# Normalized token-mixing block followed by a product-key expert layer

A Trainium2 kernel in Tile, and a series of changes to it. Each change is traced through the code, then its result is given.

Weights stream from HBM through `Stream`: SyncE loads `raw` tiles (4 slots), ScalarE rounds them to `hi` and GpSimd or VectorE forms `lo` (5 slots each). TensorE then sums three F32R products per block into six one-bank psA tiles. Top-k, gate building and row gathering are Python generators that `work` advances between weight blocks, and `later` queues the follow-up steps of a bank. The expert_u loop computes 128 blocks of activations into a_lo and a_hi, and gate_tokens brings the gates in. After psA closes, eight y banks accumulate the expert_v product and the residual, and the final normalization writes the output. `tc.manual_schedule()` keeps each engine in code order, and Tile places the semaphores and slot waits.

## The inputs

The reference program's inputs, by name, type and shape:

~~~text
x: float32 [1, 256, 2048]
norm1_g: float32 [2048]
w_in: float32 [2048, 7168]
b_gate: float32 [4096]
pool_scale: float32 [1024]
w_pool: float32 [4, 256, 512]
ln_v_g: float32 [1024]
ln_v_b: float32 [1024]
w_s: float32 [8, 128, 128]
b_s: float32 [8, 128]
w_gproj: float32 [1024, 2048]
w_out: float32 [2048, 2048]
norm2_g: float32 [2048]
w_q: float32 [2048, 2048]
sub_keys: float32 [8, 2, 128, 128]
expert_u: float32 [16384, 2048]
expert_v: float32 [16384, 2048]
final_g: float32 [2048]
~~~

## The kernel

This version passes the check below.

~~~python
from contextlib import ExitStack
import concourse.bass as bass
import concourse.tile as tile
from concourse import mybir
from concourse.masks import make_identity
from concourse._compat import with_exitstack
F32 = mybir.dt.float32
F32R = mybir.dt.float32r
F16 = mybir.dt.float16
U32 = mybir.dt.uint32
AF = mybir.ActivationFunctionType
ALU = mybir.AluOpType
AX = mybir.AxisListType
PSUM = bass.MemoryType.PSUM
P = 128
D = 2048
KC = D // P
T = 256
TB = T // P
NH = 8
TOPK = 16
NK = 128
EPS = 1e-6
WINDOWS = (2, 4, 8, 16)
NEG = -3.0e38
GSCALE = 1024.0
GP = 1024
HG = 512
RAW_BUFS = 4
BUFS = 5
AHEAD = 4
A_LO = 72
WARM = 10
NG = 32
GSTEP = 1.2
SHARE = (2, 3)
USHARE = (1, 2)
TK_CREDIT = 0.65
ND = T - NG
REP = P // NG
GATHER_LAG = 5
CREDIT = 0.5
X1_AT = 24
class Stream:
    def __init__(self, nc, raw, hi, lo):
        self.nc = nc
        self.pools = (raw, hi, lo)
        self.src = []
        self.split_it = []
        self.raw = {}
        self.parts = {}
        self.ld = self.sp = self.at = 0
        self.ahead = AHEAD
        self.share = (0, 1)
        self.before = {}
    def add(self, ap, split=True):
        self.src.append(ap)
        self.split_it.append(split)
    def load(self):
        i = self.ld
        if i in self.before:
            self.before.pop(i)()
        t = self.pools[0].tile([P, GP], F32, name="raw")
        src = self.src[i]
        if i == 0:
            for f in range(2):
                self.nc.sync.dma_start(t[:, f * HG:(f + 1) * HG], src[:, f * HG:(f + 1) * HG])
        else:
            self.nc.sync.dma_start(t if len(src.shape) == 2 else t.rearrange("p (k t) -> p k t", k=8), src)
        self.raw[i] = t
        self.ld += 1
    def split(self):
        i, f = divmod(self.sp, 2)
        if self.ld <= i:
            self.load()
        t = self.raw[i][:, f * HG:(f + 1) * HG]
        if f:
            self.raw.pop(i)
        if self.split_it[i]:
            h = self.pools[1].tile([P, HG], F32R, name="hi")
            l = self.pools[2].tile([P, HG], F32R, name="lo")
            self.nc.scalar.copy(h, t)
            eng = self.nc.gpsimd if self.sp % self.share[1] < self.share[0] else self.nc.vector
            eng.tensor_sub(l, t, h.bitcast(F32))
            self.parts[self.sp] = (h, l)
        else:
            self.parts[self.sp] = t
        self.sp += 1
    def next(self):
        n = len(self.src)
        while self.sp < min(2 * n, self.at + 1 + self.ahead):
            self.split()
        while self.ld < min(n, (self.sp + 1) // 2 + RAW_BUFS - 1):
            self.load()
        r = self.parts.pop(self.at)
        self.at += 1
        return r
@with_exitstack
def block_kernel(ctx: ExitStack, tc: tile.TileContext,
                 xT, norm1, w_v, w_in, b_gate, pool_scale, w_pool, ln_g, ln_b, w_sT, b_s,
                 w_gproj, w_out, norm2, w_q, keysT, exp_u, exp_rows, exp_v, final_g, out):
    nc = tc.nc
    V = nc.vector
    S = nc.scalar
    ctx.enter_context(tc.manual_schedule())
    def pool(stack, name, bufs=1, **kw):
        return stack.enter_context(tc.tile_pool(name=name, bufs=bufs, reuse_waits="tile", **kw))
    x1_dram = nc.dram_tensor("x1_scratch", (4, 8, P, P), F32, kind="Internal").ap()
    const = pool(ctx, "const")
    hp = pool(ctx, "hp")
    rawp = pool(ctx, "rawp", RAW_BUFS)
    hip = pool(ctx, "hip", BUFS)
    lop = pool(ctx, "lop", BUFS)
    ps_stack = ExitStack()
    psA = pool(ps_stack, "psA", 6, space=PSUM)
    st = Stream(nc, rawp, hip, lop)
    for nb in range(2):
        for kq in range(8):
            st.add(w_v[nb, kq])
    for n in range(16):
        for half in range(2):
            st.add(w_in[n, half])
    for m in range(16):
        for half in range(2):
            st.add(w_in[16 + m, half])
        for half in range(2):
            st.add(w_in[32 + m, half])
        if m % 4 == 0:
            st.add(w_pool[m // 4])
        st.add(w_gproj[m])
    for w in (w_out, w_q):
        for m in range(16):
            for half in range(2):
                st.add(w[m, half])
    for i in range(NK):
        for half in range(2):
            st.add(exp_u[i, half])
    for i in range(NK):
        if i == X1_AT:
            for c in range(4):
                st.add(x1_dram[c].rearrange("k p t -> p k t"), split=False)
        for half in (1, 0):
            st.add(exp_v[i * P:(i + 1) * P, half * GP:(half + 1) * GP])
    def bank():
        return psA.tile([P, 512], F32, name="acc")
    epst = const.tile([P, 1], F32, name="epst")
    V.memset(epst, EPS)
    warm = const.tile([P, 1], F32, name="warm")
    S.activation(warm, epst, AF.Gelu_apprx_tanh)
    with tc.tile_pool(name="wz", bufs=1, side="right") as wzp:
        wz = wzp.tile([P, 512], F16, name="wz")
        V.memset(wz, 0.0)
        wp = bank()
        for _ in range(WARM):
            nc.tensor.matmul(wp, wz[:, 0:P], wz, start=True, stop=True)
    hhl = hp.tile([P, KC, 2, T], F32R, name="hhl")
    hhi, hlo = hhl[:, :, 0], hhl[:, :, 1]
    iota = const.tile([P, NK], F16, name="iota")
    nc.gpsimd.iota(iota, pattern=[[1, NK]], base=0, channel_multiplier=0,
                   allow_small_or_imprecise_dtypes=True)
    rstd2 = const.tile([P, T], F32, name="rstd2")
    side = []
    late = []
    timed = []
    credit = [0.0]
    def work(us=CREDIT):
        for item in list(late):
            item[0] -= 1
            if item[0] <= 0:
                late.remove(item)
                item[1]()
        for item in list(timed):
            item[0] -= 1
            if item[0] <= 0:
                try:
                    item[0] = next(item[1])
                except StopIteration:
                    timed.remove(item)
        credit[0] += us
        while side and credit[0] > 0:
            try:
                credit[0] -= next(side[0])
            except StopIteration:
                side.pop(0)
        if not side:
            credit[0] = min(credit[0], 0.0)
    def later(fn, n=1):
        late.append([n, fn])
    def drain():
        while side or late or timed:
            work(10.0)
    def split(src, m, hi, lo, scale=None):
        if scale is None:
            S.copy(hi[:, m], src)
            V.tensor_sub(lo[:, m], src, hi[:, m].bitcast(F32))
        else:
            S.activation(hi[:, m], src, AF.Copy, scale=scale)
            V.scalar_tensor_tensor(lo[:, m], src, scale, hi[:, m].bitcast(F32),
                                   op0=ALU.mult, op1=ALU.subtract)
    def mm3(ps, whi, wlo, ahi, alo, first, last):
        nc.tensor.matmul(ps, whi, ahi, start=first, stop=False)
        nc.tensor.matmul(ps, whi, alo, start=False, stop=False)
        nc.tensor.matmul(ps, wlo, ahi, start=False, stop=last)
    def mm3a(ps, ahi, alo, whi, wlo, first, last):
        nc.tensor.matmul(ps, ahi, whi, start=first, stop=False)
        nc.tensor.matmul(ps, ahi, wlo, start=False, stop=False)
        nc.tensor.matmul(ps, alo, whi, start=False, stop=last)
    def run_b(ps, ahi, alo, blocks, us=CREDIT):
        for k0 in range(0, blocks, 4):
            whi, wlo = st.next()
            for b in range(4):
                k = k0 + b
                w = slice(b * P, (b + 1) * P)
                mm3(ps, whi[:, w], wlo[:, w], ahi[:, k], alo[:, k], k == 0, k == blocks - 1)
            work(us)
    mix_stack = ExitStack()
    mix = pool(mix_stack, "mix")
    one1 = mix.tile([1, 2], F32, name="one1")
    nc.gpsimd.memset(one1, 1.0)
    ones = mix.tile([P, P], F32, name="ones")
    nc.gpsimd.memset(ones, 1.0 / D)
    vecs = mix.tile([P, 16 + 16 + 32 + 8], F32, name="vecs")
    g1, g2, bg, psc = vecs[:, 0:16], vecs[:, 16:32], vecs[:, 32:64], vecs[:, 64:72]
    nc.sync.dma_start(g1, norm1)
    xt = mix.tile([P, KC, T], F32, name="xt")
    def load_x(c):
        nc.sync.dma_start(xt[:, 2 * c:2 * c + 2], xT[:, 2 * c:2 * c + 2])
    for c in range(8):
        st.before[c] = lambda c=c: load_x(c)
    rstd = mix.tile([P, T], F32, name="rstd")
    yhi = mix.tile([P, 8, T], F32R, name="yhi")
    ylo = mix.tile([P, 8, T], F32R, name="ylo")
    phi = mix.tile([P, 8, T], F32R, name="phi")
    plo = mix.tile([P, 8, T], F32R, name="plo")
    def mean_square(acc, dst):
        ms = bank()
        nc.tensor.matmul(ms[:, :T], ones, acc, start=True, stop=True)
        S.activation(dst, ms[:, :T], AF.Sqrt, bias=epst)
        V.reciprocal(dst, dst)
    sgu_stack = ExitStack()
    sgu = pool(sgu_stack, "sgu")
    sgt = pool(sgu_stack, "sgt", 2)
    vln = sgu.tile([P, TB, 1024], F32, name="vln")
    lngb = sgu.tile([P, 2, 1024], F32, name="lngb")
    wsT = sgu.tile([P, NH, P], F32, name="wsT")
    bsr = sgu.tile([P, NH, P], F32, name="bsr")
    inv = sgu.tile([P, 4, TOPK], F32, name="inv")
    accq = sgu.tile([P, T], F32, name="accq")
    rs = sgu.tile([P, TB], F32, name="rs")
    def squares(k):
        if k == 0:
            S.activation(accq, xt[:, k], AF.Square)
        else:
            sq = sgt.tile([P, T], F32, name="sq")
            S.activation(sq, xt[:, k], AF.Square)
            V.tensor_add(accq, accq, sq)
    def setup():
        for dst, src in ((vecs[:, 16:32], norm2), (bg, b_gate), (psc, pool_scale),
                         (lngb[:, 0], ln_g.to_broadcast([P, 1024])),
                         (lngb[:, 1], ln_b.to_broadcast([P, 1024])), (wsT, w_sT),
                         (bsr, b_s.to_broadcast([P, 1024]).rearrange("p (h t) -> p h t", h=NH))):
            nc.sync.dma_start(dst, src)
        pos = sgt.tile([P, TOPK], F32, name="pos")
        nc.gpsimd.iota(pos, pattern=[[1, TOPK]], base=1, channel_multiplier=0,
                       allow_small_or_imprecise_dtypes=True)
        for g, w in enumerate(WINDOWS):
            V.tensor_scalar(inv[:, g], pos, float(w), None, op0=ALU.min)
        V.reciprocal(inv, inv)
        nc.gpsimd.affine_select(wsT, wsT, pattern=[[0, NH], [1, P]], compare_op=ALU.is_ge,
                                fill=0.0, base=0, channel_multiplier=-1)
    st.load()
    for m in range(2):
        split(xt[:, m], m, hhi, hlo, scale=g1[:, m:m + 1])
    vacc = []
    for nb in range(2):
        st.ahead = AHEAD if nb else 1
        acc = [bank() for _ in range(TB)]
        vacc.append(acc)
        for kq in range(8):
            for k in (2 * kq, 2 * kq + 1):
                whi, wlo = st.next()
                if nb == 0 and k + 2 < KC:
                    split(xt[:, k + 2], k + 2, hhi, hlo, scale=g1[:, k + 2:k + 3])
                for tb in range(TB):
                    ts = slice(tb * P, (tb + 1) * P)
                    mm3a(acc[tb], hhi[:, k, ts], hlo[:, k, ts], whi, wlo, k == 0, k == KC - 1)
            if nb == 0 and kq == 7:
                setup()
            if nb == 1:
                if kq < 4:
                    for k in range(4 * kq, 4 * kq + 4):
                        squares(k)
                elif kq == 5:
                    mean_square(accq, rstd)
                elif kq == 7:
                    pt = bank()
                    for tb in range(TB):
                        nc.tensor.matmul(pt[:, 2 * tb:2 * tb + 2], rstd[0:1, tb * P:(tb + 1) * P], one1,
                                         start=True, stop=True)
                    V.tensor_copy(rs, pt[:, 0:4:2])
    for nb in range(2):
        for tb in range(TB):
            S.activation(vln[:, tb, nb * 512:(nb + 1) * 512], vacc[nb][tb], AF.Gelu_apprx_tanh,
                         scale=rs[:, tb:tb + 1])
    def layer_norm():
        mvs, sds = [], []
        for tb in range(TB):
            stats = sgt.tile([P, 2, 6], F32, name="stats")
            for nb in range(2):
                V.bn_stats(stats[:, nb], vln[:, tb, nb * 512:(nb + 1) * 512])
                yield 0.6
            mv = sgt.tile([P, 2], F32, name="mv")
            V.bn_aggr(mv, stats)
            mvs.append(mv)
        for tb in range(TB):
            sd = sgt.tile([P, 1], F32, name="sd")
            S.activation(sd, mvs[tb][:, 1:2], AF.Sqrt, bias=epst)
            sds.append(sd)
        yield 0.3
        for tb in range(TB):
            V.reciprocal(sds[tb], sds[tb])
            V.tensor_scalar(vln[:, tb], vln[:, tb], mvs[tb][:, 0:1], sds[tb], op0=ALU.subtract, op1=ALU.mult)
            yield 0.8
            nc.gpsimd.tensor_mul(vln[:, tb], vln[:, tb], lngb[:, 0])
            nc.gpsimd.tensor_add(vln[:, tb], vln[:, tb], lngb[:, 1])
    side.append(layer_norm())
    for c in range(8):
        ps = bank()
        run_b(ps[:, :T], hhi, hlo, KC, 0.3)
        z = sgt.tile([P, 16 + T], F32, name="z")
        nc.gpsimd.memset(z[:, 0:16], 0.0)
        V.tensor_mul(z[:, 16:], ps[:, :T], rstd)
        g = c // 2
        cur, w = z, 1
        while w < WINDOWS[g]:
            nxt = sgt.tile([P, 16 + T], F32, name=f"zw{w}")
            f = 2 * w - 1
            nc.gpsimd.tensor_add(nxt[:, f:], cur[:, f:], cur[:, f - w:16 + T - w])
            cur, w = nxt, 2 * w
        def pooled(c=c, g=g, w=w, cur=cur, z=z):
            pl = sgt.tile([P, T], F32, name="pl")
            V.scalar_tensor_tensor(pl, cur[:, 16:], 1.0 / w, z[:, 16:], op0=ALU.mult, op1=ALU.subtract)
            V.tensor_mul(pl[:, 0:16], cur[:, 16:32], inv[:, g])
            V.tensor_sub(pl[:, 0:16], pl[:, 0:16], z[:, 16:32])
            split(pl, c, phi, plo, scale=psc[:, c:c + 1])
        later(pooled, 4)
    while side:
        work(10.0)
    for c in range(8):
        ps = bank()
        run_b(ps[:, :T], hhi, hlo, KC)
        pv = bank()
        for tb in range(TB):
            nc.tensor.matmul(pv[:, tb * P:(tb + 1) * P], vln[:, tb, c * P:(c + 1) * P],
                             wsT[:, c], start=True, stop=True)
        u = sgt.tile([P, T], F32, name="u")
        V.tensor_mul(u, ps[:, :T], rstd)
        S.activation(u, u, AF.Gelu_apprx_tanh)
        sv = sgt.tile([P, T], F32, name="sv")
        V.tensor_add(sv.rearrange("p (b t) -> p b t", b=TB),
                     pv[:, :T].rearrange("p (b t) -> p b t", b=TB),
                     bsr[:, c, None, :].to_broadcast([P, TB, P]))
        def gated(c=c, u=u, sv=sv):
            V.tensor_mul(sv, sv, u)
            split(sv, c, yhi, ylo)
        later(gated)
    drain()
    sgu_stack.close()
    mrg_stack = ExitStack()
    mrg = pool(mrg_stack, "mrg")
    mrt = pool(mrg_stack, "mrt", 2)
    mhi = mrg.tile([P, KC, T], F32R, name="mhi")
    mlo = mrg.tile([P, KC, T], F32R, name="mlo")
    yps = mrg.tile([P, 4, T], F32, name="yps")
    for m in range(KC):
        gates = []
        for j in range(2):
            ps = bank()
            run_b(ps[:, :T], hhi, hlo, KC)
            gt = mrt.tile([P, T], F32, name=f"gate{j}")
            V.tensor_mul(gt, ps[:, :T], rstd)
            S.activation(gt, gt, AF.Sigmoid, bias=bg[:, 16 * j + m:16 * j + m + 1])
            gates.append(gt)
        if m % 4 == 0:
            for j in range(4):
                if j % 2 == 0:
                    whi, wlo = st.next()
                py = bank()
                for kb in range(2):
                    s = slice((2 * (j % 2) + kb) * P, (2 * (j % 2) + kb + 1) * P)
                    c = 2 * (m // 4) + kb
                    mm3(py[:, :T], whi[:, s], wlo[:, s], phi[:, c], plo[:, c], kb == 0, kb == 1)
                S.copy(yps[:, j], py[:, :T])
        ps = bank()
        run_b(ps[:, :T], yhi, ylo, 8)
        V.tensor_mul(gates[0], gates[0], yps[:, m % 4])
        V.tensor_mul(gates[1], gates[1], ps[:, :T])
        V.tensor_add(gates[0], gates[0], gates[1])
        split(gates[0], m, mhi, mlo)
    accq = mrg.tile([P, T], F32, name="accq2")
    for m in range(KC):
        ps = bank()
        run_b(ps[:, :T], mhi, mlo, KC)
        V.tensor_add(xt[:, m], xt[:, m], ps[:, :T])
        split(xt[:, m], m, hhi, hlo, scale=g2[:, m:m + 1])
        if m == 0:
            S.activation(accq, xt[:, m], AF.Square)
        else:
            sq = mrt.tile([P, T], F32, name="sq2")
            S.activation(sq, xt[:, m], AF.Square)
            V.tensor_add(accq, accq, sq)
        if m % 8 == 7:
            for tb in range(TB):
                nc.gpsimd.dma_start(x1_dram[2 * tb + m // 8].rearrange("k p t -> p k t"),
                                    xt[:, m - 7:m + 1, tb * P:(tb + 1) * P])
    ghiT = const.tile([P, T], F16, name="ghiT")
    gloT = const.tile([P, T], F16, name="gloT")
    iT = const.tile([P, T], F16, name="iT")
    jT = const.tile([P, T], F16, name="jT")
    gs = pool(ctx, "gs", side="right")
    idxP = gs.tile([P, 2, P // REP], U32, name="idxP")
    act2 = gs.tile([P, 2, P // REP], F32, name="act2")
    act = act2[:, 0]
    gateP = gs.tile([P, P // REP], F32, name="gateP")
    rsP = gs.tile([P, 1], F32, name="rsP")
    ps = bank()
    run_b(ps[:, :T], hhi, hlo, KC)
    mean_square(accq, rstd2)
    mrg_stack.close()
    mix_stack.close()
    alo_pool = pool(ctx, "alo")
    a_lo = alo_pool.tile([P, A_LO, ND], F32, name="a_lo")
    tk_stack = ExitStack()
    tk = pool(tk_stack, "tk")
    tkt = pool(tk_stack, "tkt", 2)
    keys = tk.tile([P, 16, NK], F32, name="keys")
    nc.gpsimd.dma_start(keys, keysT)
    ident = tk.tile([P, P], F32, name="ident")
    make_identity(nc, ident)
    tv = tk.tile([P, TB, NH, 2, TOPK], F32, name="tv")
    tix = tk.tile([P, TB, NH, 2, TOPK], U32, name="tix")
    cv = tk.tile([P, TB, NH, TOPK], F32, name="cv")
    cix = tk.tile([P, TB, NH, TOPK], U32, name="cix")
    def top16(jobs, width, cost):
        for src, val, idx in jobs:
            V.max(val[:, 0:8], src)
        yield cost * len(jobs)
        for src, val, idx in jobs:
            V.max_index(idx[:, 0:8], val[:, 0:8], src)
        yield cost * len(jobs)
        reps = []
        for src, val, idx in jobs:
            rep = tkt.tile([P, width], F32, name=f"rep{width}", bufs=len(jobs))
            V.match_replace(rep, val[:, 0:8], src, NEG)
            reps.append(rep)
        yield cost * len(jobs)
        for (src, val, idx), rep in zip(jobs, reps):
            V.max(val[:, 8:16], rep)
        yield cost * len(jobs)
        for (src, val, idx), rep in zip(jobs, reps):
            V.max_index(idx[:, 8:16], val[:, 8:16], rep)
        yield cost * len(jobs)
    def topk_head(h, sc):
        yield from top16([(sc[half][:, tb], tv[:, tb, h, half], tix[:, tb, h, half])
                          for tb in range(TB) for half in range(2)], NK, 0.21)
        jobs = []
        for tb in range(TB):
            cand = tkt.tile([P, TOPK, TOPK], F32, name="cand")
            V.tensor_add(cand, tv[:, tb, h, 0, :, None].to_broadcast([P, TOPK, TOPK]),
                         tv[:, tb, h, 1, None, :].to_broadcast([P, TOPK, TOPK]))
            jobs.append((cand.rearrange("p a b -> p (a b)"), cv[:, tb, h], cix[:, tb, h]))
            yield 0.35
        yield from top16(jobs, 256, 0.34)
    def finish_topk():
        tif = tk.tile([P, TB, NH, 2, TOPK], F32, name="tif")
        ab = tk.tile([P, 2, TB * NH, TOPK], U32, name="ab")
        abf = tk.tile([P, 2, TB * NH, TOPK], F32, name="abf")
        V.tensor_copy(tif, tix)
        cixv = cix.rearrange("p b h k -> p (b h) k")
        V.tensor_scalar(ab[:, 0], cixv, 4, None, op0=ALU.logical_shift_right)
        V.tensor_scalar(ab[:, 1], cixv, 15, None, op0=ALU.bitwise_and)
        V.tensor_copy(abf, ab)
        yield 1.6
        sel = tk.tile([P, 2, TB * NH, TOPK], F32, name="sel")
        io16 = tk.tile([P, TOPK], F32, name="io16")
        V.tensor_copy(io16, iota[:, 0:TOPK])
        tifv = tif.rearrange("p b h f k -> p (b h) f k")
        for f in range(2):
            for r in range(0, TB * NH, 2):
                oh = tkt.tile([P, 2, TOPK, TOPK], F32, name="oh")
                V.tensor_tensor(oh, abf[:, f, r:r + 2, :, None].to_broadcast([P, 2, TOPK, TOPK]),
                                io16[:, None, None, :].to_broadcast([P, 2, TOPK, TOPK]), op=ALU.is_equal)
                V.tensor_mul(oh, oh, tifv[:, r:r + 2, f, None, :].to_broadcast([P, 2, TOPK, TOPK]))
                yield 1.2
                V.tensor_reduce(sel[:, f, r:r + 2], oh, axis=AX.X, op=ALU.add)
                yield 0.6
        cvv = cv.rearrange("p b h k -> p (b h) k")
        ex = tk.tile([P, TB * NH, TOPK], F32, name="ex")
        V.tensor_sub(ex, cvv, cvv[:, :, 0:1].to_broadcast([P, TB * NH, TOPK]))
        S.activation(ex, ex, AF.Exp)
        sm = tk.tile([P, TB * NH], F32, name="sm")
        V.tensor_reduce(sm, ex, axis=AX.X, op=ALU.add)
        V.tensor_scalar(sm, sm, 1.0 / GSCALE, None, op0=ALU.mult)
        V.reciprocal(sm, sm)
        V.tensor_mul(ex, ex, sm[:, :, None].to_broadcast([P, TB * NH, TOPK]))
        yield 3.0
        gT = tk.tile([P, T], F32, name="gT")
        for src, dst in ((sel[:, 0], iT), (sel[:, 1], jT), (ex, gT)):
            pt = bank()
            for tb in range(TB):
                nc.tensor.transpose(pt[:, tb * P:(tb + 1) * P],
                                    src[:, tb * NH:(tb + 1) * NH].rearrange("p h k -> p (h k)"), ident)
            S.copy(dst, pt[:, :T])
            yield 0.1
        V.tensor_copy(ghiT, gT)
        V.tensor_sub(gloT, gT, ghiT)
        yield 0.6
        last = slice((TB - 1) * NH, TB * NH)
        idf = tk.tile([P, NH, TOPK], F32, name="idf")
        V.scalar_tensor_tensor(idf, sel[:, 0, last], float(NK), sel[:, 1, last], op0=ALU.mult, op1=ALU.add)
        one2 = tk.tile([1, 2], F32, name="one2")
        V.memset(one2, 1.0)
        wide = tk.tile([P, P], F32, name="wide")
        V.tensor_copy(wide.rearrange("p (r t) -> p r t", r=REP), ident[:, None, P - NG:].to_broadcast([P, REP, NG]))
        rw = tk.tile([1, P], F32, name="rw")
        V.tensor_copy(rw.rearrange("p (r t) -> p r t", r=REP), rstd2[0:1, None, ND:].to_broadcast([1, REP, NG]))
        yield 2.5
        pt = bank()
        nc.tensor.matmul(pt[:, 0:P], wide, idf.rearrange("p h k -> p (h k)"), start=True, stop=True)
        nc.tensor.matmul(pt[:, P:2 * P], wide, ex[:, last].rearrange("p h k -> p (h k)"), start=True, stop=True)
        nc.tensor.matmul(pt[:, 2 * P:2 * P + 2], rw, one2, start=True, stop=True)
        yield 1.0
        for r in range(REP):
            b = slice(r * NG, (r + 1) * NG)
            for f in range(2):
                V.tensor_scalar(idxP[b, f], pt[b, r * NG:(r + 1) * NG], 2.0, float(f), op0=ALU.mult, op1=ALU.add)
            V.tensor_copy(gateP[b], pt[b, P + r * NG:P + (r + 1) * NG])
        V.tensor_copy(rsP, pt[:, 2 * P:2 * P + 1])
        yield 1.0
    sc_keep = {}
    def scores(n, qt):
        sp = bank()
        for tb in range(TB):
            nc.tensor.matmul(sp[:, tb * P:(tb + 1) * P], qt[:, tb * P:(tb + 1) * P], keys[:, n],
                             start=True, stop=True)
        sc = tkt.tile([P, TB, NK], F32, name="sc", bufs=12)
        S.copy(sc, sp[:, :T].rearrange("p (b n) -> p b n", b=TB))
        sc_keep[n] = sc
        if n % 2:
            side.append(topk_head(n // 2, [sc_keep.pop(n - 1), sc_keep.pop(n)]))
    def query(ps):
        qt = tkt.tile([P, T], F32, name="qt")
        V.tensor_mul(qt, ps[:, :T], rstd2)
        return qt
    qt = query(ps)
    st.share = SHARE
    for n in range(1, 16):
        ps = bank()
        run_b(ps[:, :T], hhi, hlo, KC, TK_CREDIT)
        scores(n - 1, qt)
        qt = query(ps)
    state = {"a_hi": None, "done": 0, "tdone": 0}
    def a_parts(i0, i1):
        if i0 < A_LO:
            yield a_lo, i0, min(i1, A_LO), i0
        if i1 > A_LO:
            f = max(i0, A_LO)
            yield state["a_hi"], f - A_LO, i1 - A_LO, f
    def gate_tokens():
        tmp = pool(tmp_stack, "tmp", 2, side="right")
        io4 = tmp.tile([P, NK, 4], F16, name="io4", bufs=1)
        V.tensor_copy(io4, iota[:, :, None].to_broadcast([P, NK, 4]))
        def over(tab, t0):
            return tab[:, None, t0:t0 + 4].to_broadcast([P, NK, 4])
        def product(t0, oj, gh, gl):
            pg = bank()
            for t in range(4):
                o = pg[:, t * NK:(t + 1) * NK]
                nc.tensor.matmul(o, oj[:, :, t], gh[:, :, t], start=True, stop=False)
                nc.tensor.matmul(o, oj[:, :, t], gl[:, :, t], start=False, stop=True)
            later(lambda: place(t0, pg))
        def place(t0, pg):
            pgt = pg.rearrange("p (t i) -> p i t", t=4)
            n = state["done"]
            for a, l0, l1, i0 in a_parts(n, NK):
                S.activation(a[:, l0:l1, t0:t0 + 4], pgt[:, i0:i0 + l1 - l0], AF.Copy, scale=1.0 / GSCALE)
            def multiply():
                for a, l0, l1, i0 in a_parts(0, n):
                    V.scalar_tensor_tensor(a[:, l0:l1, t0:t0 + 4], pgt[:, i0:i0 + l1 - l0], 1.0 / GSCALE,
                                           a[:, l0:l1, t0:t0 + 4], op0=ALU.mult, op1=ALU.mult)
            later(multiply)
            state["tdone"] = t0 + 4
        for t0 in range(0, ND, 4):
            oj = tmp.tile([P, NK, 4], F16, name="oj")
            gh = tmp.tile([P, NK, 4], F16, name="gh")
            gl = tmp.tile([P, NK, 4], F16, name="gl")
            V.tensor_tensor(oj, io4, over(jT, t0), op=ALU.is_equal)
            V.tensor_tensor(gh, io4, over(iT, t0), op=ALU.is_equal)
            yield GSTEP
            V.tensor_tensor(gl, gh, over(gloT, t0), op=ALU.mult)
            V.tensor_tensor(gh, gh, over(ghiT, t0), op=ALU.mult)
            later(lambda t0=t0, oj=oj, gh=gh, gl=gl: product(t0, oj, gh, gl), 3)
            yield GSTEP
    def evac(i, ps):
        (a, l, _, _), = a_parts(i, i + 1)
        x = ps[:, 0:ND]
        t = evp.tile([P, ND], F32, name="ev")
        def join():
            V.tensor_add(x, x, t)
            V.tensor_mul(x, x, rstd2[:, 0:ND])
            later(act_on)
        def act_on():
            td = state["tdone"]
            if td < ND:
                S.activation(a[:, l, td:], x[:, td:], AF.Gelu_apprx_tanh)
            if td > 0:
                S.activation(x[:, :td], x[:, :td], AF.Gelu_apprx_tanh)
                later(lambda: V.tensor_mul(a[:, l, :td], a[:, l, :td], x[:, :td]))
            state["done"] = i + 1
        S.copy(t, ps[:, ND:2 * ND])
        later(join)
    def run_u(ps):
        o2 = ps[:, 0:2 * ND].rearrange("p (f t) -> p f t", f=2)
        o1 = ps[:, 0:ND]
        for k0 in range(0, KC, 4):
            whi, wlo = st.next()
            for k in range(k0, k0 + 4):
                w = slice((k - k0) * P, (k - k0 + 1) * P)
                if k < KC - 1:
                    nc.tensor.matmul(o2, whi[:, w], hhl[:, k, :, 0:ND], start=(k == 0), stop=False)
                    nc.tensor.matmul(o1, wlo[:, w], hhl[:, k, 0, 0:ND], start=False, stop=False)
                else:
                    nc.tensor.matmul(o1, wlo[:, w], hhl[:, k, 0, 0:ND], start=False, stop=False)
                    nc.tensor.matmul(o2, whi[:, w], hhl[:, k, :, 0:ND], start=False, stop=True)
            work(CREDIT if state['a_hi'] is not None else TK_CREDIT)
    def gather_tokens():
        with tc.tile_pool(name="idr", bufs=1, side="right", reuse_waits="tile") as idr:
            identf = idr.tile([P, P], F32, name="identf")
            make_identity(nc, identf)
            identr = idr.tile([P, P], F32R, name="identr")
            V.tensor_copy(identr, identf)
            yield 4
            for q4 in range(4):
                pt = bank()
                for k in range(4 * q4, 4 * q4 + 4):
                    for f in range(2):
                        nc.tensor.matmul(pt[0:NG, (k % 4) * P:(k % 4 + 1) * P], hhl[:, k, f, ND:], identr,
                                         start=(f == 0), stop=(f == 1))
                later(lambda q4=q4, pt=pt: S.copy(h2n[0:NG, q4 * 512:(q4 + 1) * 512], pt[0:NG]))
                yield 1
        side.append(gate_tokens())
        yield 1
        for r in range(1, REP):
            nc.gpsimd.dma_start(h2n[r * NG:(r + 1) * NG], h2n[0:NG])
        def fetch(n):
            r = rp.tile([P, GP], F32, name="rows", bufs=2)
            nc.gpsimd.indirect_dma_start(out=r, out_offset=None, in_=exp_rows,
                                         in_offset=bass.IndirectOffsetOnAxis(ap=idxP[:, n % 2, n // 2, None], axis=0))
            return r
        n_rows = 2 * (P // REP)
        got = [fetch(0), fetch(1)]
        yield 8
        for n in range(n_rows):
            r = got.pop(0)
            V.scalar_tensor_tensor(r, r, 1.0, h2n[:, (n % 2) * GP:(n % 2 + 1) * GP], op0=ALU.mult, op1=ALU.mult,
                                   accum_out=act2[:, n % 2, n // 2, None])
            yield 2
            if n + 2 < n_rows:
                got.append(fetch(n + 2))
            yield GATHER_LAG - 2
        V.tensor_add(act, act2[:, 0], act2[:, 1])
        S.activation(act, act, AF.Gelu_apprx_tanh, scale=rsP)
        V.scalar_tensor_tensor(act, act, 1.0 / GSCALE, gateP, op0=ALU.mult, op1=ALU.mult)
        while side or late:
            yield 1
        state["r"].close()
        tmp_stack.close()
        ag_pool = pool(ctx, "ag")
        state["ag"] = a_g = ag_pool.tile([P, NK, NG], F32, name="a_g")
        ge_stack = ExitStack()
        ge = pool(ge_stack, "ge", side="right")
        co = ge.tile([P, NG], F32, name="co")
        coh = ge.tile([P, NG], F32R, name="coh")
        col = ge.tile([P, NG], F32, name="col")
        with tc.tile_pool(name="gf", bufs=1, side="right", reuse_waits="tile") as gf:
            identf = gf.tile([P, P], F32, name="identf2")
            make_identity(nc, identf)
            cb = gf.tile([P, P], F32, name="cb")
            V.memset(cb, 0.0)
            fold = gf.tile([P, NG], F32, name="fold")
            yield 3
            V.tensor_reduce(fold, identf.rearrange("p (r t) -> p t r", r=REP), axis=AX.X, op=ALU.add)
            for r in range(REP):
                b = slice(r * NG, (r + 1) * NG)
                V.tensor_copy(cb[b, r * NG:(r + 1) * NG], act[b])
            yield 2
            pt = bank()
            nc.tensor.matmul(pt[:, 0:NG], cb, fold, start=True, stop=True)
        yield 1
        V.tensor_copy(co, pt[:, 0:NG])
        V.tensor_copy(coh, co)
        V.tensor_sub(col, co, coh.bitcast(F32))
        ge2 = pool(ge_stack, "ge2", 2, side="right")
        io2 = iota[:, :, None].to_broadcast([P, NK, 2])
        yield 2
        banks = {}
        def product(t0, oj, gh, gl):
            if t0 % 4 == 0:
                banks[0] = bank()
            pg = banks[0]
            for t in range(2):
                o = pg[:, (t0 % 4 + t) * P:(t0 % 4 + t + 1) * P]
                nc.tensor.matmul(o, oj[:, :, t], gh[:, :, t], start=True, stop=False)
                nc.tensor.matmul(o, oj[:, :, t], gl[:, :, t], start=False, stop=True)
            if t0 % 4 == 2:
                later(lambda: S.copy(a_g[:, :, t0 - 2:t0 + 2], pg.rearrange("p (t i) -> p i t", t=4)))
        for t0 in range(0, NG, 2):
            oj = ge2.tile([P, NK, 2], F32R, name="goj")
            oi = ge2.tile([P, NK, 2], F16, name="goi", bufs=1)
            for o, tab in ((oj, jT), (oi, iT)):
                V.tensor_tensor(o, io2, tab[:, None, ND + t0:ND + t0 + 2].to_broadcast([P, NK, 2]), op=ALU.is_equal)
            yield 1
            gh = ge2.tile([P, NK, 2], F32R, name="ggh")
            gl = ge2.tile([P, NK, 2], F32R, name="ggl")
            V.tensor_tensor(gh, oi, co[:, None, t0:t0 + 2].to_broadcast([P, NK, 2]), op=ALU.mult)
            for t in range(2):
                V.tensor_scalar(gl[:, :, t], oi[:, :, t], col[:, t0 + t:t0 + t + 1], None, op0=ALU.mult)
            later(lambda t0=t0, oj=oj, gh=gh, gl=gl: product(t0, oj, gh, gl), 3)
            yield 1
        while late:
            yield 1
        ge_stack.close()
    cparts = {}
    def coef(i):
        (a, l0, _, _), = a_parts(i, i + 1)
        chi = cpool.tile([P, T], F32R, name="chi")
        clo = cpool.tile([P, T], F32R, name="clo")
        for sl, src in ((slice(0, ND), a[:, l0]), (slice(ND, T), state["ag"][:, i])):
            S.copy(chi[:, sl], src)
            V.tensor_sub(clo[:, sl], src, chi[:, sl].bitcast(F32))
        return chi, clo
    evp = pool(ctx, "evp", side="right")
    tmp_stack = ExitStack()
    for i in range(NK):
        ps = bank()
        run_u(ps)
        if i == 0:
            scores(15, qt)
            side.append(finish_topk())
        if state["a_hi"] is None and not side and i > 0:
            tk_stack.close()
            st.share = USHARE
            ahi_pool = pool(ctx, "ahi")
            state["a_hi"] = ahi_pool.tile([P, NK - A_LO, ND], F32, name="a_hi")
            state["r"] = ExitStack()
            rp = pool(state["r"], "rp")
            h2n = rp.tile([P, D], F32, name="h2n")
            timed.append([1, gather_tokens()])
        if i == NK - 1:
            while side or timed:
                work(10.0)
            cpool = pool(ctx, "cpool", 2, side="right")
            cparts[0] = coef(0)
        later(lambda i=i, ps=ps: evac(i, ps))
    drain()
    ps_stack.close()
    psY = pool(ctx, "psY", space=PSUM)
    y = [[psY.tile([P, 512], F32, name=f"y{tb}{n}") for n in range(4)] for tb in range(TB)]
    spare = a_lo.rearrange("p a t -> p (a t)")
    identv = spare[:, 0:P]
    ssq = spare[:, P:P + 10]
    fg = spare[:, 2 * P:2 * P + D]
    VORDER = (2, 3, 0, 1)
    def v_mm(i, n, tb, w, last=False):
        ts = slice(tb * P, (tb + 1) * P)
        mm3a(y[tb][n], cparts[i][0][:, ts], cparts[i][1][:, ts], w[0], w[1], i == 0, last)
    def square(tb, n):
        q = spare[:, (4 + 2 * tb) * D + n * 512:(4 + 2 * tb) * D + (n + 1) * 512]
        S.activation(q, y[tb][n], AF.Square, accum_out=ssq[:, 4 * tb + n:4 * tb + n + 1])
    for i in range(NK - 1):
        cparts[i + 1] = coef(i + 1)
        if i == X1_AT - 4:
            nc.gpsimd.memset(identv, 0.0)
            nc.gpsimd.affine_select(identv, identv, pattern=[[-1, P]], compare_op=ALU.not_equal,
                                    fill=1.0, base=0, channel_multiplier=1)
            S.activation(ssq[:, 0:1], epst, AF.Sqrt)
            nc.gpsimd.dma_start(fg, final_g.to_broadcast([P, D]))
        if i == X1_AT:
            for c in range(4):
                for f in range(2):
                    xr = st.next()
                    for k in range(4):
                        nc.tensor.matmul(y[c // 2][2 * (c % 2) + f][:, k * P:(k + 1) * P],
                                         xr[:, k * P:(k + 1) * P], identv, start=False, stop=False)
        for n in VORDER:
            w = st.next()
            for tb in (1, 0):
                v_mm(i, n, tb, w)
    ws = [st.next() for _ in range(4)]
    rt = [ssq[:, 8 + tb:9 + tb] for tb in range(TB)]
    def norm(tb):
        V.tensor_reduce(rt[tb], ssq[:, 4 * tb:4 * tb + 4], axis=AX.X, op=ALU.add)
        S.activation(rt[tb], rt[tb], AF.Sqrt, bias=epst, scale=1.0 / D)
        V.reciprocal(rt[tb], rt[tb])
    for tb in range(TB):
        for n, w in zip(VORDER, ws):
            v_mm(NK - 1, n, tb, w, True)
            square(tb, n)
        norm(tb)
        for n in VORDER:
            s = slice(n * 512, (n + 1) * 512)
            z = spare[:, (3 + 2 * tb) * D + n * 512:(3 + 2 * tb) * D + (n + 1) * 512]
            V.scalar_tensor_tensor(z, y[tb][n], rt[tb], fg[:, s], op0=ALU.mult, op1=ALU.mult)
            nc.sync.dma_start(out[tb * P:(tb + 1) * P, s], z)
def _layout(inp):
    import numpy as np
    def c(a):
        return np.ascontiguousarray(a)
    def cols(w, nk):
        k, n = w.shape
        return c(w.reshape(k // (nk * P), nk, P, n // P, P).transpose(3, 0, 2, 1, 4)
                 .reshape(n // P, k // (nk * P), P, nk * P))
    def vec(a):
        return c(a.reshape(-1, P).T)
    a = {k: np.asarray(v) for k, v in inp.items()}
    w_in = a["w_in"]
    wb = np.concatenate([w_in[:, 0:2048], w_in[:, 3072:7168]], axis=1)
    wv = w_in[:, 2048:3072].reshape(8, 2, P, 2, 512).transpose(3, 0, 2, 1, 4).reshape(2, 8, P, GP)
    return [
        ("xT", c(a["x"][0].T.reshape(KC, P, T).transpose(1, 0, 2))),
        ("norm1", vec(a["norm1_g"])),
        ("w_v", c(wv)),
        ("w_in", cols(wb, 8)),
        ("b_gate", vec(a["b_gate"])),
        ("pool_scale", vec(a["pool_scale"])),
        ("w_pool", c(a["w_pool"].reshape(4, 2, P, 4, P).transpose(0, 2, 3, 1, 4).reshape(4, P, GP))),
        ("ln_g", c(a["ln_v_g"].reshape(1, 1024))),
        ("ln_b", c(a["ln_v_b"].reshape(1, 1024))),
        ("w_sT", c(a["w_s"].transpose(2, 0, 1))),
        ("b_s", c(a["b_s"].reshape(1, 1024))),
        ("w_gproj", cols(a["w_gproj"], 8)[:, 0]),
        ("w_out", cols(a["w_out"], 8)),
        ("norm2", vec(a["norm2_g"])),
        ("w_q", cols(a["w_q"], 8)),
        ("keysT", c(a["sub_keys"].reshape(16, NK, P).transpose(2, 0, 1))),
        ("exp_u", c(a["expert_u"].reshape(NK, P, 2, 8, P).transpose(0, 2, 4, 3, 1).reshape(NK, 2, P, GP))),
        ("exp_rows", c(a["expert_u"].reshape(2 * NK * NK, GP))),
        ("exp_v", c(a["expert_v"])),
        ("final_g", c(a["final_g"].reshape(1, D))),
    ]
def kernel(**inputs):
    import numpy as _np
    import concourse.bacc as _bacc
    from concourse.bass_utils import run_bass_kernel_spmd as _run
    nc = _bacc.Bacc("TRN2", target_bir_lowering=False, num_devices=1)
    arrays, args = {}, []
    for name, a in _layout(inputs):
        a = _np.ascontiguousarray(a)
        arrays["in_" + name] = a
        args.append(nc.dram_tensor("in_" + name, a.shape, mybir.dt.from_np(a.dtype), kind="ExternalInput").ap())
    args.append(nc.dram_tensor("out_y", (T, D), F32, kind="ExternalOutput").ap())
    with tile.TileContext(nc) as tc:
        block_kernel(tc, *args)
    r = _run(nc, [arrays], core_ids=[0])
    return r.results[0]["out_y"].reshape(1, T, D)
~~~

## The check

Each version is built for the chip and then run in the instruction-level simulator with its race detector on. The run must end, and the outputs must be finite and agree with the reference within bounds. A version can fail by a data race (a PSUM bank conflict among them), a semaphore race, a deadlock, NaN or inf, wrong values, a read of memory that it has not written, or a refusal by the build. The simulator fills memory that was never written with NaN and refuses most reads of bytes that still belong to an earlier tile. Tile gives a tile its slot at its first write; tiles of one tag take their slots in the order in which the code first writes them, while other ready work may be reordered; a deadlock over slots is found when the kernel is built.

## Change 1, to the kernel above

~~~diff
--- before.py
+++ after.py
@@ -639,19 +639,17 @@
             make_identity(nc, identf)
             identr = idr.tile([P, P], F32R, name="identr")
             V.tensor_copy(identr, identf)
-            yield 4
             for q4 in range(4):
                 pt = bank()
                 for k in range(4 * q4, 4 * q4 + 4):
                     for f in range(2):
                         nc.tensor.matmul(pt[0:NG, (k % 4) * P:(k % 4 + 1) * P], hhl[:, k, f, ND:], identr,
                                          start=(f == 0), stop=(f == 1))
-                later(lambda q4=q4, pt=pt: S.copy(h2n[0:NG, q4 * 512:(q4 + 1) * 512], pt[0:NG]))
-                yield 1
+                S.copy(h2n[0:NG, q4 * 512:(q4 + 1) * 512], pt[0:NG])
+            for r in range(1, REP):
+                nc.gpsimd.dma_start(h2n[r * NG:(r + 1) * NG], h2n[0:NG])
         side.append(gate_tokens())
         yield 1
-        for r in range(1, REP):
-            nc.gpsimd.dma_start(h2n[r * NG:(r + 1) * NG], h2n[0:NG])
         def fetch(n):
             r = rp.tile([P, GP], F32, name="rows", bufs=2)
             nc.gpsimd.indirect_dma_start(out=r, out_offset=None, in_=exp_rows,
~~~

The change makes gather_tokens build identr, run the four groups of matmuls, copy each pt into h2n with a direct S.copy and issue the replicating DMAs, all without a yield. Two things are to be checked: whether each of the four pt tiles taken in a row finds a psA slot whose earlier readers are already issued, and whether all four copies into h2n[0:NG] precede the DMAs that read it.

`timed.append([1, gather_tokens()])` stands ahead of that trip's `later(lambda i=i, ps=ps: evac(i, ps))`, and the step runs in the next trip's first `work`, which takes `late` before `timed`. By then this evac has issued its `S.copy(t, ps[:, ND:2 * ND])`, with join and act_on still to come, and the new trip's ps is accumulating. With tdone at 0 an evac has three steps, one per `work`, and run_u calls `work` four times, so older ones are finished; `not side` means finish_topk has read its banks. Two of psA's 6 slots are open and four are left for four pt tiles, each read by the `S.copy` issued right behind its matmuls.

The copies write columns `q4 * 512:(q4 + 1) * 512`, four times 512, all 2048 of D. `for r in range(1, REP)` comes after the q4 loop. Its three DMAs read `h2n[0:NG]`, so Tile makes each wait for all four writes, and they write rows 32 to 127 only. idr closes with its readers issued, before gate_tokens opens tmp.

Verdict: it passes the check.

Result: the version passed the check.

## Change 2, to the kernel above

~~~diff
--- before.py
+++ after.py
@@ -724,7 +724,7 @@
             gl = ge2.tile([P, NK, 2], F32R, name="ggl")
             V.tensor_tensor(gh, oi, co[:, None, t0:t0 + 2].to_broadcast([P, NK, 2]), op=ALU.mult)
             for t in range(2):
-                V.tensor_scalar(gl[:, :, t], oi[:, :, t], col[:, t0 + t:t0 + t + 1], None, op0=ALU.mult)
+                S.activation(gl[:, :, t], oi[:, :, t], AF.Copy, scale=col[:, t0 + t:t0 + t + 1])
             later(lambda t0=t0, oj=oj, gh=gh, gl=gl: product(t0, oj, gh, gl), 3)
             yield 1
         while late:
@@ -762,7 +762,6 @@
             cpool = pool(ctx, "cpool", 2, side="right")
             cparts[0] = coef(0)
         later(lambda i=i, ps=ps: evac(i, ps))
-    drain()
     ps_stack.close()
     psY = pool(ctx, "psY", space=PSUM)
     y = [[psY.tile([P, 512], F32, name=f"y{tb}{n}") for n in range(4)] for tb in range(TB)]
@@ -796,6 +795,8 @@
             w = st.next()
             for tb in (1, 0):
                 v_mm(i, n, tb, w)
+            if late:
+                work()
     ws = [st.next() for _ in range(4)]
     rt = [ssq[:, 8 + tb:9 + tb] for tb in range(TB)]
     def norm(tb):
~~~

The change computes gl with S.activation, removes drain() before ps_stack.close(), and calls work() inside the expert_v loop while late has entries. Two things are to be checked: whether the last ps keeps its bank through every step of its evac, with no wait cycle between y, the stream splits and those steps, and whether gl holds the scaled oi for both t before product reads it.

The eight y tiles are [128, 512] F32, 2 KiB each, and PSUM has 8 banks, so psY needs the bank of the last ps. At `ps_stack.close()` evac(127) is still in `late`. Its four steps run one per `work()`, after n = 2, 3, 0 and 1 of trip i = 0; the third, act_on, reads ps on ScalarE. TensorE takes matmuls in program order and stops at y's first ones, n = 2, waiting for ps.

Call the first expert_v half p0. The n = 2 `st.next()` leaves p0 to p4 in hip's 5 slots. The n = 3 `st.next()` issues `self.nc.scalar.copy(h, t)` for p5 and needs p0's slot, which stays taken until the n = 2 matmuls have read it. ScalarE's queue is strict FIFO (the Trainium skill, "PSUM — Partial Sum Buffer"), so act_on's Gelu sits behind that copy. y waits for ps, ps for ScalarE, ScalarE for p0, p0 for y. rawp's 4 slots hold p4 to p11 with p5 unread, so the n = 0 load stops too.

gl is in order: both `S.activation` calls precede the queued product.

Verdict: it deadlocks.

Result: the version deadlocked.

~~~text
DeadlockException: Deadlock detected!
Tile raw_17333 (needed by I-17334, InstDMACopy from kernel.py::69) is waiting for a slot of tag 'raw' (without tag= or offset=, a tile's tag is its name) of pool 'rawp' (bufs=4); all of that tag's slots are held by raw_17193, raw_17222, raw_17252, raw_17307.
Tile hi_17317 (needed by I-17319, InstTensorCopy from kernel.py::82) is waiting for a slot of tag 'hi' (without tag= or offset=, a tile's tag is its name) of pool 'hip' (bufs=5); all of that tag's slots are held by hi_17218, hi_17234, hi_17248, hi_17263, hi_17303.
If the tiles on a line above must be live at the same time, raise bufs= for their tag or give some of them another tag.
  line 863, in kernel: with tile.TileContext(nc) as tc:
~~~

## Change 3, to the kernel above

~~~diff
--- before.py
+++ after.py
@@ -686,14 +686,12 @@
             identf = gf.tile([P, P], F32, name="identf2")
             make_identity(nc, identf)
             cb = gf.tile([P, P], F32, name="cb")
-            V.memset(cb, 0.0)
+            nc.gpsimd.memset(cb, 0.0)
             fold = gf.tile([P, NG], F32, name="fold")
-            yield 3
             V.tensor_reduce(fold, identf.rearrange("p (r t) -> p t r", r=REP), axis=AX.X, op=ALU.add)
             for r in range(REP):
                 b = slice(r * NG, (r + 1) * NG)
                 V.tensor_copy(cb[b, r * NG:(r + 1) * NG], act[b])
-            yield 2
             pt = bank()
             nc.tensor.matmul(pt[:, 0:NG], cb, fold, start=True, stop=True)
         yield 1
~~~

The change zeroes cb with nc.gpsimd.memset in place of V.memset and removes two yields, so fold, cb and the matmul into pt are issued in one step. Two things are to be checked: whether the GpSimd zeroing of cb is complete before the act blocks are copied in, and whether pt gets a psA slot and its matmul's inputs without a wait on work issued later.

`nc.gpsimd.memset(cb, 0.0)` writes all 128 columns of cb. The four `V.tensor_copy(cb[b, r * NG:(r + 1) * NG], act[b])` write 32 by 32 blocks of the same tile on another engine and stand after it in the code. Tile tracks write after write, so VectorE waits for the memset's completion, and no zero lands on top of an act block. act was last written by a VectorE `scalar_tensor_tensor` issued before.

The step begins where `while side or late:` ends, so side and late are both empty: every queued evac and product has issued its reads of its bank. Only the current trip's ps is open, one of psA's 6 slots, which leaves five for pt. From there to `pt = bank()` there is no yield, so nothing enters between. The matmul reads cb and fold; the memset, the four copies, make_identity and the `V.tensor_reduce` into fold are all issued before it. pt's reader `V.tensor_copy(co, pt[:, 0:NG])` follows one yield later, and the next ps has the other four slots.

Verdict: it passes the check.

Result: the version passed the check.

## Change 4, to the kernel above

~~~diff
--- before.py
+++ after.py
@@ -634,21 +634,19 @@
                     nc.tensor.matmul(o2, whi[:, w], hhl[:, k, :, 0:ND], start=False, stop=True)
             work(CREDIT if state['a_hi'] is not None else TK_CREDIT)
     def gather_tokens():
-        with tc.tile_pool(name="idr", bufs=1, side="right", reuse_waits="tile") as idr:
-            identf = idr.tile([P, P], F32, name="identf")
-            make_identity(nc, identf)
-            identr = idr.tile([P, P], F32R, name="identr")
-            V.tensor_copy(identr, identf)
-            yield 4
-            for q4 in range(4):
-                pt = bank()
-                for k in range(4 * q4, 4 * q4 + 4):
-                    for f in range(2):
-                        nc.tensor.matmul(pt[0:NG, (k % 4) * P:(k % 4 + 1) * P], hhl[:, k, f, ND:], identr,
-                                         start=(f == 0), stop=(f == 1))
-                later(lambda q4=q4, pt=pt: S.copy(h2n[0:NG, q4 * 512:(q4 + 1) * 512], pt[0:NG]))
-                yield 1
-        side.append(gate_tokens())
+        identf = rp.tile([P, GP], F32, name="rows", bufs=2)[:, 0:P]
+        make_identity(nc, identf)
+        identr = state["a_hi"][:, 0, 0:P].bitcast(F32R)
+        V.tensor_copy(identr, identf)
+        yield 4
+        for q4 in range(4):
+            pt = bank()
+            for k in range(4 * q4, 4 * q4 + 4):
+                for f in range(2):
+                    nc.tensor.matmul(pt[0:NG, (k % 4) * P:(k % 4 + 1) * P], hhl[:, k, f, ND:], identr,
+                                     start=(f == 0), stop=(f == 1))
+            later(lambda q4=q4, pt=pt: S.copy(h2n[0:NG, q4 * 512:(q4 + 1) * 512], pt[0:NG]))
+            yield 1
         yield 1
         for r in range(1, REP):
             nc.gpsimd.dma_start(h2n[r * NG:(r + 1) * NG], h2n[0:NG])
@@ -724,7 +722,7 @@
             gl = ge2.tile([P, NK, 2], F32R, name="ggl")
             V.tensor_tensor(gh, oi, co[:, None, t0:t0 + 2].to_broadcast([P, NK, 2]), op=ALU.mult)
             for t in range(2):
-                V.tensor_scalar(gl[:, :, t], oi[:, :, t], col[:, t0 + t:t0 + t + 1], None, op0=ALU.mult)
+                S.activation(gl[:, :, t], oi[:, :, t], AF.Copy, scale=col[:, t0 + t:t0 + t + 1])
             later(lambda t0=t0, oj=oj, gh=gh, gl=gl: product(t0, oj, gh, gl), 3)
             yield 1
         while late:
@@ -756,13 +754,13 @@
             rp = pool(state["r"], "rp")
             h2n = rp.tile([P, D], F32, name="h2n")
             timed.append([1, gather_tokens()])
+            side.append(gate_tokens())
         if i == NK - 1:
             while side or timed:
                 work(10.0)
             cpool = pool(ctx, "cpool", 2, side="right")
             cparts[0] = coef(0)
         later(lambda i=i, ps=ps: evac(i, ps))
-    drain()
     ps_stack.close()
     psY = pool(ctx, "psY", space=PSUM)
     y = [[psY.tile([P, 512], F32, name=f"y{tb}{n}") for n in range(4)] for tb in range(TB)]
@@ -796,6 +794,8 @@
             w = st.next()
             for tb in (1, 0):
                 v_mm(i, n, tb, w)
+            if late:
+                work()
     ws = [st.next() for _ in range(4)]
     rt = [ssq[:, 8 + tb:9 + tb] for tb in range(TB)]
     def norm(tb):
~~~

The change places identf in a rows tile and identr in a_hi, queues gate_tokens alongside gather_tokens, computes gl on ScalarE, and runs leftover late entries in the expert_v loop instead of drain(). Two things are to be checked: whether identr stays intact in a_hi until the last matmul that reads it, and whether the last ps keeps its bank through its evac without a wait cycle with y.

Count `work` calls from the two appends. gather_tokens starts in call 1, yields 4, and issues q4 = 0 to 3 in calls 5 to 8. gate_tokens pays 1.2 per step from 0.5 per call: steps in calls 1 and 3, product three calls later in 6, place in 7. `late` runs before `timed`, so place writes `a[:, l0:l1, t0:t0 + 4]`, including columns 0 to 3 of identr, ahead of the q4 = 2 matmuls. identr is damaged and h2n is wrong in its values; the build stops earlier, below.

y's eight 2 KiB tiles take all 8 banks, including the last ps's. evac(127) runs one step per `work()` inside trip i = 0, with act_on's Gelu after n = 0. TensorE stops at the n = 2 matmuls, waiting for ps. hip's 5 slots hold halves p0 to p4; the n = 3 `self.nc.scalar.copy(h, t)` for p5 needs p0's slot, held by those matmuls. The Gelu is behind it on ScalarE, so ps is never released and the ring closes. With p5 unread, rawp's 4 slots stay full at the n = 0 load.

Verdict: it deadlocks.

Result: the version deadlocked.

~~~text
DeadlockException: Deadlock detected!
Tile raw_17330 (needed by I-17331, InstDMACopy from kernel.py::69) is waiting for a slot of tag 'raw' (without tag= or offset=, a tile's tag is its name) of pool 'rawp' (bufs=4); all of that tag's slots are held by raw_17190, raw_17219, raw_17249, raw_17304.
Tile hi_17314 (needed by I-17316, InstTensorCopy from kernel.py::82) is waiting for a slot of tag 'hi' (without tag= or offset=, a tile's tag is its name) of pool 'hip' (bufs=5); all of that tag's slots are held by hi_17215, hi_17231, hi_17245, hi_17260, hi_17300.
If the tiles on a line above must be live at the same time, raise bufs= for their tag or give some of them another tag.
  line 862, in kernel: with tile.TileContext(nc) as tc:
~~~

## Change 5, to the kernel above

~~~diff
--- before.py
+++ after.py
@@ -634,21 +634,19 @@
                     nc.tensor.matmul(o2, whi[:, w], hhl[:, k, :, 0:ND], start=False, stop=True)
             work(CREDIT if state['a_hi'] is not None else TK_CREDIT)
     def gather_tokens():
-        with tc.tile_pool(name="idr", bufs=1, side="right", reuse_waits="tile") as idr:
-            identf = idr.tile([P, P], F32, name="identf")
-            make_identity(nc, identf)
-            identr = idr.tile([P, P], F32R, name="identr")
-            V.tensor_copy(identr, identf)
-            yield 4
-            for q4 in range(4):
-                pt = bank()
-                for k in range(4 * q4, 4 * q4 + 4):
-                    for f in range(2):
-                        nc.tensor.matmul(pt[0:NG, (k % 4) * P:(k % 4 + 1) * P], hhl[:, k, f, ND:], identr,
-                                         start=(f == 0), stop=(f == 1))
-                later(lambda q4=q4, pt=pt: S.copy(h2n[0:NG, q4 * 512:(q4 + 1) * 512], pt[0:NG]))
-                yield 1
-        side.append(gate_tokens())
+        identf = rp.tile([P, GP], F32, name="rows", bufs=2)[:, 0:P]
+        make_identity(nc, identf)
+        identr = state["a_hi"][:, 0, 0:P].bitcast(F32R)
+        V.tensor_copy(identr, identf)
+        yield 4
+        for q4 in range(4):
+            pt = bank()
+            for k in range(4 * q4, 4 * q4 + 4):
+                for f in range(2):
+                    nc.tensor.matmul(pt[0:NG, (k % 4) * P:(k % 4 + 1) * P], hhl[:, k, f, ND:], identr,
+                                     start=(f == 0), stop=(f == 1))
+            later(lambda q4=q4, pt=pt: S.copy(h2n[0:NG, q4 * 512:(q4 + 1) * 512], pt[0:NG]))
+            yield 1
         yield 1
         for r in range(1, REP):
             nc.gpsimd.dma_start(h2n[r * NG:(r + 1) * NG], h2n[0:NG])
@@ -724,7 +722,7 @@
             gl = ge2.tile([P, NK, 2], F32R, name="ggl")
             V.tensor_tensor(gh, oi, co[:, None, t0:t0 + 2].to_broadcast([P, NK, 2]), op=ALU.mult)
             for t in range(2):
-                V.tensor_scalar(gl[:, :, t], oi[:, :, t], col[:, t0 + t:t0 + t + 1], None, op0=ALU.mult)
+                S.activation(gl[:, :, t], oi[:, :, t], AF.Copy, scale=col[:, t0 + t:t0 + t + 1])
             later(lambda t0=t0, oj=oj, gh=gh, gl=gl: product(t0, oj, gh, gl), 3)
             yield 1
         while late:
@@ -762,7 +760,6 @@
             cpool = pool(ctx, "cpool", 2, side="right")
             cparts[0] = coef(0)
         later(lambda i=i, ps=ps: evac(i, ps))
-    drain()
     ps_stack.close()
     psY = pool(ctx, "psY", space=PSUM)
     y = [[psY.tile([P, 512], F32, name=f"y{tb}{n}") for n in range(4)] for tb in range(TB)]
@@ -796,6 +793,8 @@
             w = st.next()
             for tb in (1, 0):
                 v_mm(i, n, tb, w)
+            if late:
+                work()
     ws = [st.next() for _ in range(4)]
     rt = [ssq[:, 8 + tb:9 + tb] for tb in range(TB)]
     def norm(tb):
~~~

The change places identf in a rows tile and identr in a_hi, removes side.append(gate_tokens()) from gather_tokens, computes gl on ScalarE, and runs leftover late entries in the expert_v loop instead of drain(). Two things are to be checked: whether the last ps keeps its bank through its evac without a wait cycle with y, and whether a_lo and a_hi carry their gates when coef reads them.

The eight y tiles of [128, 512] F32 take 2 KiB each, all 8 banks of PSUM, so psY needs the bank of the last ps. evac(127) is still in `late` at `ps_stack.close()`. Its steps run one per `work()`: `S.copy` into t after the n = 2 matmuls of i = 0, join after n = 3, act_on's Gelu after n = 0. TensorE takes matmuls in program order and stops at n = 2, waiting for ps.

With p0 the first expert_v half, the n = 2 `st.next()` fills hip's 5 slots with p0 to p4. The n = 3 `st.next()` issues `self.nc.scalar.copy(h, t)` for p5 and needs p0's slot, which the n = 2 matmuls hold. act_on's Gelu, ps's last reader, is behind that copy on ScalarE. The ring is y, ps, ScalarE, p0, y. With p5 unread, rawp's 4 slots keep p4 to p11 and the n = 0 load stops too.

The gates fail as well: with `side.append(gate_tokens())` removed, tdone stays 0 and coef reads bare Gelu values. The build meets the ring before any value is computed.

Verdict: it deadlocks.

Result: the version deadlocked.

~~~text
DeadlockException: Deadlock detected!
Tile raw_16096 (needed by I-16097, InstDMACopy from kernel.py::69) is waiting for a slot of tag 'raw' (without tag= or offset=, a tile's tag is its name) of pool 'rawp' (bufs=4); all of that tag's slots are held by raw_15958, raw_15986, raw_16016, raw_16070.
Tile hi_16080 (needed by I-16082, InstTensorCopy from kernel.py::82) is waiting for a slot of tag 'hi' (without tag= or offset=, a tile's tag is its name) of pool 'hip' (bufs=5); all of that tag's slots are held by hi_15982, hi_15998, hi_16012, hi_16027, hi_16066.
If the tiles on a line above must be live at the same time, raise bufs= for their tag or give some of them another tag.
  line 861, in kernel: with tile.TileContext(nc) as tc:
~~~
